# Reordering the first modulation's row sums and last-column matmuls on the tensor engine, with new accumulation start flags in the statistics bank

A Trainium2 kernel in raw Bass, reviewed for correctness before it was run.

## The reference

~~~python
import jax, jax.numpy as jnp
from jax import lax
import numpy as np
import math
D_MODEL = 1024
BATCH = 1
SEQ = 256
DEPTH = 1
HEAD_DIM = 64
D_MIX = D_MODEL
GDN_HEADS = (D_MIX // 2) // HEAD_DIM
GDN_WIDTH = GDN_HEADS * HEAD_DIM
SWA_Q_HEADS = (D_MIX - GDN_WIDTH) // HEAD_DIM
SWA_KV_HEADS = 2
SWA_GROUP = SWA_Q_HEADS // SWA_KV_HEADS
SWA_WIDTH = SWA_Q_HEADS * HEAD_DIM
SWA_KV_WIDTH = SWA_KV_HEADS * HEAD_DIM
WINDOW = 128
CONV_WIDTH = 4
CHUNK = 64
D_FF = ((8 * D_MODEL // 3 + 255) // 256) * 256
PROJ_WIDTH = 4 * GDN_WIDTH + 2 * GDN_HEADS + SWA_WIDTH + 2 * SWA_KV_WIDTH
EPS = 1e-6
def rms_norm(x, w):
    xf = x.astype(jnp.float32)
    y = xf * lax.rsqrt(jnp.mean(xf * xf, axis=-1, keepdims=True) + EPS)
    return (y * w.astype(jnp.float32)).astype(x.dtype)
def l2_norm(x):
    xf = x.astype(jnp.float32)
    return xf * lax.rsqrt(jnp.sum(xf * xf, axis=-1, keepdims=True) + EPS)
def causal_depthwise_conv(x, w):
    return lax.conv_general_dilated(
        x, w.astype(x.dtype), window_strides=(1,), padding=[(CONV_WIDTH - 1, 0)],
        dimension_numbers=('NWC', 'WIO', 'NWC'), feature_group_count=x.shape[-1])
def gated_delta_rule_chunked(q, k, v, g, beta):
    B, T, H, Dk = q.shape
    Dv = v.shape[-1]
    N = T // CHUNK
    def chunks(t):
        t = t.reshape((B, N, CHUNK, H) + t.shape[3:])
        return jnp.moveaxis(t, 3, 1)
    q = chunks(q) * (Dk ** -0.5)
    k, v, g, beta = chunks(k), chunks(v), chunks(g), chunks(beta)
    G = jnp.cumsum(g, axis=-1)
    idx = jnp.arange(CHUNK)
    causal = idx[:, None] >= idx[None, :]
    strict = idx[:, None] > idx[None, :]
    decay = jnp.exp(jnp.where(causal, G[..., :, None] - G[..., None, :], -jnp.inf))
    kb = k * beta[..., None]
    A = jnp.where(strict, jnp.einsum('bhncd,bhnsd->bhncs', kb, k) * decay, 0.0)
    L = A + jnp.eye(CHUNK, dtype=A.dtype)
    rhs = jnp.concatenate([v * beta[..., None], kb * jnp.exp(G)[..., None]], axis=-1)
    sol = lax.linalg.triangular_solve(L, rhs, left_side=True, lower=True, unit_diagonal=True)
    u, w = sol[..., :Dv], sol[..., Dv:]
    qk = jnp.where(causal, jnp.einsum('bhncd,bhnsd->bhncs', q, k) * decay, 0.0)
    q_dec = q * jnp.exp(G)[..., None]
    k_dec = k * jnp.exp(G[..., -1:] - G)[..., None]
    chunk_decay = jnp.exp(G[..., -1])
    xs = tuple(jnp.moveaxis(t, 2, 0) for t in (u, w, qk, q_dec, k_dec, chunk_decay))
    def step(S, inp):
        u_c, w_c, qk_c, qd_c, kd_c, dec_c = inp
        v_new = u_c - jnp.einsum('bhcd,bhde->bhce', w_c, S)
        o = jnp.einsum('bhcd,bhde->bhce', qd_c, S) + jnp.einsum('bhcs,bhse->bhce', qk_c, v_new)
        S = S * dec_c[..., None, None] + jnp.einsum('bhcd,bhce->bhde', kd_c, v_new)
        return S, o
    S0 = jnp.zeros((B, H, Dk, Dv), jnp.float32)
    _, o = lax.scan(step, S0, xs)
    return jnp.transpose(o, (1, 0, 3, 2, 4)).reshape(B, T, H, Dv)
def sliding_window_attention(q, k, v, sinks):
    B, T, Hq, D = q.shape
    NB = T // WINDOW
    qb = q.reshape(B, NB, WINDOW, SWA_KV_HEADS, SWA_GROUP, D)
    def banded(t):
        t = t.reshape(B, NB, WINDOW, SWA_KV_HEADS, D)
        prev = jnp.pad(t, ((0, 0), (1, 0), (0, 0), (0, 0), (0, 0)))[:, :-1]
        return jnp.concatenate([prev, t], axis=2)
    kw, vw = banded(k), banded(v)
    s = jnp.einsum('bnqhgd,bnkhd->bhgnqk', qb, kw).astype(jnp.float32) * (D ** -0.5)
    qi = jnp.arange(WINDOW)[:, None] + WINDOW
    ki = jnp.arange(2 * WINDOW)[None, :]
    dist = (qi - ki).astype(jnp.float32)
    in_window = (qi - ki >= 0) & (qi - ki < WINDOW)
    key_exists = (jnp.arange(NB)[:, None] * WINDOW + ki - WINDOW) >= 0
    mask = in_window[None] & key_exists[:, None, :]
    slopes = 2.0 ** (-8.0 * (jnp.arange(Hq, dtype=jnp.float32) + 1.0) / Hq)
    slopes = slopes.reshape(SWA_KV_HEADS, SWA_GROUP)
    s = s - slopes[:, :, None, None, None] * dist
    s = jnp.where(mask, s, -jnp.inf)
    sink = sinks.astype(jnp.float32).reshape(SWA_KV_HEADS, SWA_GROUP)[None, :, :, None, None, None]
    m = jnp.maximum(jnp.max(s, axis=-1, keepdims=True), sink)
    p = jnp.exp(s - m)
    p = p / (jnp.sum(p, axis=-1, keepdims=True) + jnp.exp(sink - m))
    o = jnp.einsum('bhgnqk,bnkhd->bnqhgd', p.astype(v.dtype), vw)
    return o.reshape(B, T, Hq * D)
def first_inputs(seed: int = 0) -> dict:
    key = jax.random.key(seed)
    ks = jax.random.split(key, 20)
    f32 = jnp.float32
    nrm = lambda k, shape, scale: jax.random.normal(k, shape, f32) * scale
    gain = lambda k, shape: 1.0 + 0.1 * jax.random.normal(k, shape, f32)
    a_init = jax.random.uniform(ks[6], (DEPTH, GDN_HEADS), f32, 1.0, 16.0)
    dt = jnp.exp(jax.random.uniform(ks[7], (DEPTH, GDN_HEADS), f32, np.log(1e-3), np.log(1e-1)))
    return {
        'x': nrm(ks[0], (BATCH, SEQ, D_MODEL), 1.0),
        'c': nrm(ks[1], (BATCH, D_MODEL), 1.0),
        'w_ada': nrm(ks[2], (DEPTH, D_MODEL, 6 * D_MODEL), D_MODEL ** -0.5),
        'b_ada': nrm(ks[3], (DEPTH, 6 * D_MODEL), 0.1),
        'norm1_w': gain(ks[4], (DEPTH, D_MODEL)),
        'w_in': nrm(ks[5], (DEPTH, D_MODEL, PROJ_WIDTH), D_MODEL ** -0.5),
        'conv_w': nrm(ks[8], (DEPTH, CONV_WIDTH, 1, 3 * GDN_WIDTH), CONV_WIDTH ** -0.5),
        'a_log': jnp.log(a_init),
        'dt_bias': dt + jnp.log(-jnp.expm1(-dt)),
        'gdn_norm_w': gain(ks[9], (DEPTH, HEAD_DIM)),
        'q_norm_w': gain(ks[10], (DEPTH, HEAD_DIM)),
        'k_norm_w': gain(ks[11], (DEPTH, HEAD_DIM)),
        'sinks': nrm(ks[12], (DEPTH, SWA_Q_HEADS), 1.0),
        'w_out': nrm(ks[13], (DEPTH, D_MIX, D_MODEL), D_MIX ** -0.5),
        'norm2_w': gain(ks[14], (DEPTH, D_MODEL)),
        'w_gate': nrm(ks[15], (DEPTH, D_MODEL, D_FF), D_MODEL ** -0.5),
        'w_up': nrm(ks[16], (DEPTH, D_MODEL, D_FF), D_MODEL ** -0.5),
        'w_down': nrm(ks[17], (DEPTH, D_FF, D_MODEL), D_FF ** -0.5),
    }
def first_block(x, c, w_ada, b_ada, norm1_w, w_in, conv_w, a_log, dt_bias, gdn_norm_w,
              q_norm_w, k_norm_w, sinks, w_out, norm2_w, w_gate, w_up, w_down):
    B, T, _ = x.shape
    split_sizes = (GDN_WIDTH,) * 4 + (GDN_HEADS,) * 2 + (SWA_WIDTH, SWA_KV_WIDTH, SWA_KV_WIDTH)
    split_points = []
    acc = 0
    for sz in split_sizes[:-1]:
        acc += sz
        split_points.append(acc)
    c_act = jax.nn.silu(c)
    for l in range(DEPTH):
        mod = (c_act @ w_ada[l] + b_ada[l])[:, None, :]
        shift1, scale1, gate1, shift2, scale2, gate2 = jnp.split(mod, 6, axis=-1)
        h = rms_norm(x, norm1_w[l]) * (1.0 + scale1) + shift1
        proj = h @ w_in[l]
        gq, gk, gv, gz, ga, gb, sq, sk, sv = jnp.split(proj, split_points, axis=-1)
        qkv = jax.nn.silu(causal_depthwise_conv(jnp.concatenate([gq, gk, gv], axis=-1), conv_w[l]))
        gq, gk, gv = jnp.split(qkv, 3, axis=-1)
        heads = lambda t: t.reshape(B, T, -1, HEAD_DIM)
        q_g = l2_norm(heads(gq))
        k_g = l2_norm(heads(gk))
        v_g = heads(gv).astype(jnp.float32)
        beta = jax.nn.sigmoid(gb.astype(jnp.float32))
        g = -jnp.exp(a_log[l].astype(jnp.float32)) * jax.nn.softplus(
            ga.astype(jnp.float32) + dt_bias[l].astype(jnp.float32))
        o_g = gated_delta_rule_chunked(q_g, k_g, v_g, g, beta).astype(x.dtype)
        o_g = rms_norm(o_g, gdn_norm_w[l]) * jax.nn.silu(heads(gz))
        o_g = o_g.reshape(B, T, GDN_WIDTH)
        q_s = rms_norm(heads(sq), q_norm_w[l])
        k_s = rms_norm(heads(sk), k_norm_w[l])
        v_s = heads(sv)
        o_s = sliding_window_attention(q_s, k_s, v_s, sinks[l])
        mixed = jnp.concatenate([o_g, o_s], axis=-1) @ w_out[l]
        x = x + gate1 * mixed
        h2 = rms_norm(x, norm2_w[l]) * (1.0 + scale2) + shift2
        ffn = (jax.nn.silu(h2 @ w_gate[l]) * (h2 @ w_up[l])) @ w_down[l]
        x = x + gate2 * ffn
    return x
DEPTH_2 = 2
N_MIXERS = 2
N_HEADS = 16
HEAD_DIM_2 = D_MODEL // N_HEADS
CONV_WIDTH_2 = 3
BRANCHES = ((128, 1), (512, 4), (2048, 16))
NUM_BUCKETS = 32
MAX_DISTANCE = 2048
D_FF_2 = ((8 * D_MODEL // 3 + 255) // 256) * 256
NEG_INF = -1e30
def rms_norm_2(x, g):
    xf = x.astype(jnp.float32)
    y = xf * lax.rsqrt(jnp.mean(xf * xf, axis=-1, keepdims=True) + EPS)
    return (y * g.astype(jnp.float32)).astype(x.dtype)
def t5_bucket(dist):
    exact = NUM_BUCKETS // 2
    df = jnp.maximum(dist, 1).astype(jnp.float32)
    large = exact + (jnp.log(df / exact) / math.log(MAX_DISTANCE / exact)
                     * (NUM_BUCKETS - exact)).astype(jnp.int32)
    large = jnp.minimum(large, NUM_BUCKETS - 1)
    return jnp.where(dist < exact, dist, large)
def short_conv_mixer(h, w_in, conv_k, w_out):
    b, c, u = jnp.split(h @ w_in, 3, axis=-1)
    y = lax.conv_general_dilated(
        c * u, conv_k[:, None, :].astype(u.dtype),
        window_strides=(1,), padding=[(CONV_WIDTH_2 - 1, 0)],
        dimension_numbers=("NWC", "WIO", "NWC"),
        feature_group_count=D_MODEL)
    return (b * y) @ w_out
def dilated_branch(q, k, v, rel_bias, window, dilation):
    bsz, seq, nh, dh = q.shape
    blk = window // dilation
    L = seq // dilation
    nb = -(-L // blk)
    Lp = nb * blk
    def sub(t):
        t = t.reshape(bsz, L, dilation, nh, dh).transpose(0, 2, 1, 3, 4)
        t = jnp.pad(t, ((0, 0), (0, 0), (0, Lp - L), (0, 0), (0, 0)))
        return t.reshape(bsz, dilation, nb, blk, nh, dh)
    def with_prev(t):
        prev = jnp.pad(t, ((0, 0), (0, 0), (1, 0), (0, 0), (0, 0), (0, 0)))[:, :, :-1]
        return jnp.concatenate([prev, t], axis=3)
    qb = sub(q)
    kk = with_prev(sub(k))
    vv = with_prev(sub(v))
    s = jnp.einsum("brnqhd,brnkhd->brnhqk", qb, kk,
                   preferred_element_type=jnp.float32) * (HEAD_DIM_2 ** -0.5)
    qi = jnp.arange(blk)[:, None]
    ki = jnp.arange(2 * blk)[None, :]
    rel = qi + blk - ki
    band = (rel >= 0) & (rel <= blk)
    valid_start = (jnp.arange(nb)[:, None, None] > 0) | (ki >= blk)[None]
    mask = band[None] & valid_start
    bias = rel_bias[t5_bucket(jnp.clip(rel, 0) * dilation)]
    s = s + bias.transpose(2, 0, 1).astype(jnp.float32)
    s = jnp.where(mask[:, None], s, NEG_INF)
    lse = jax.nn.logsumexp(s, axis=-1)
    p = jnp.exp(s - lse[..., None])
    o = jnp.einsum("brnhqk,brnkhd->brnqhd", p.astype(v.dtype), vv,
                   preferred_element_type=jnp.float32)
    o = o.reshape(bsz, dilation, Lp, nh, dh)[:, :, :L]
    o = o.transpose(0, 2, 1, 3, 4).reshape(bsz, seq, nh, dh)
    lse = lse.transpose(0, 1, 2, 4, 3).reshape(bsz, dilation, Lp, nh)[:, :, :L]
    lse = lse.transpose(0, 2, 1, 3).reshape(bsz, seq, nh)
    return o, lse
def dilated_attention_mixer(h, w_qkv, w_out, rel_bias):
    bsz, seq, _ = h.shape
    qkv = (h @ w_qkv).reshape(bsz, seq, 3, N_HEADS, HEAD_DIM_2)
    q, k, v = qkv[:, :, 0], qkv[:, :, 1], qkv[:, :, 2]
    outs, lses = [], []
    for window, dilation in BRANCHES:
        o, l = dilated_branch(q, k, v, rel_bias, window, dilation)
        outs.append(o)
        lses.append(l)
    alpha = jax.nn.softmax(jnp.stack(lses, axis=0), axis=0)
    o = jnp.sum(alpha[..., None] * jnp.stack(outs, axis=0), axis=0)
    return o.reshape(bsz, seq, D_MODEL).astype(h.dtype) @ w_out
def swiglu(h, w_gate, w_up, w_down):
    return (jax.nn.silu(h @ w_gate) * (h @ w_up)) @ w_down
def second_inputs(seed: int = 0) -> dict:
    key = jax.random.key(seed)
    ks = jax.random.split(key, 14)
    n_conv = (DEPTH_2 + 1) // 2
    n_attn = DEPTH_2 // 2
    f32 = jnp.float32
    nrm = lambda k, shape, scale: jax.random.normal(k, shape, f32) * scale
    return {
        "x": nrm(ks[0], (BATCH, SEQ, D_MODEL), 1.0),
        "mix_norm": 1.0 + nrm(ks[1], (DEPTH_2, D_MODEL), 0.05),
        "ffn_norm": 1.0 + nrm(ks[2], (DEPTH_2, D_MODEL), 0.05),
        "final_norm": 1.0 + nrm(ks[3], (D_MODEL,), 0.05),
        "conv_w_in": nrm(ks[4], (n_conv, D_MODEL, 3 * D_MODEL), D_MODEL ** -0.5),
        "conv_kernel": nrm(ks[5], (n_conv, CONV_WIDTH_2, D_MODEL), CONV_WIDTH_2 ** -0.5),
        "conv_w_out": nrm(ks[6], (n_conv, D_MODEL, D_MODEL), D_MODEL ** -0.5),
        "attn_w_qkv": nrm(ks[7], (n_attn, D_MODEL, 3 * D_MODEL), D_MODEL ** -0.5),
        "attn_w_out": nrm(ks[8], (n_attn, D_MODEL, D_MODEL), D_MODEL ** -0.5),
        "rel_bias": nrm(ks[9], (NUM_BUCKETS, N_HEADS), 0.2),
        "ffn_w_gate": nrm(ks[10], (DEPTH_2, D_MODEL, D_FF_2), D_MODEL ** -0.5),
        "ffn_w_up": nrm(ks[11], (DEPTH_2, D_MODEL, D_FF_2), D_MODEL ** -0.5),
        "ffn_w_down": nrm(ks[12], (DEPTH_2, D_FF_2, D_MODEL), D_FF_2 ** -0.5),
    }
def second_block(x, mix_norm, ffn_norm, final_norm, conv_w_in, conv_kernel, conv_w_out,
              attn_w_qkv, attn_w_out, rel_bias, ffn_w_gate, ffn_w_up, ffn_w_down):
    for i in range(DEPTH_2):
        h = rms_norm_2(x, mix_norm[i])
        j = i // N_MIXERS
        if i % N_MIXERS == 0:
            x = x + short_conv_mixer(h, conv_w_in[j], conv_kernel[j], conv_w_out[j])
        else:
            x = x + dilated_attention_mixer(h, attn_w_qkv[j], attn_w_out[j], rel_bias)
        h = rms_norm_2(x, ffn_norm[i])
        x = x + swiglu(h, ffn_w_gate[i], ffn_w_up[i], ffn_w_down[i])
    return rms_norm_2(x, final_norm)
def setup_inputs(seed=0):
    out = dict(first_inputs(seed))
    for name, value in second_inputs(seed + 1).items():
        if name != "x":
            out[name + "_2"] = value
    return out
def reference(
    x, c, w_ada, b_ada, norm1_w, w_in, conv_w, a_log, dt_bias, gdn_norm_w, q_norm_w, k_norm_w,
    sinks, w_out, norm2_w, w_gate, w_up, w_down, mix_norm_2, ffn_norm_2, final_norm_2,
    conv_w_in_2, conv_kernel_2, conv_w_out_2, attn_w_qkv_2, attn_w_out_2, rel_bias_2,
    ffn_w_gate_2, ffn_w_up_2, ffn_w_down_2,
):
    x = first_block(
        x, c, w_ada, b_ada, norm1_w, w_in, conv_w, a_log, dt_bias, gdn_norm_w, q_norm_w,
        k_norm_w, sinks, w_out, norm2_w, w_gate, w_up, w_down,
    )
    return second_block(
        x, mix_norm_2, ffn_norm_2, final_norm_2, conv_w_in_2, conv_kernel_2, conv_w_out_2,
        attn_w_qkv_2, attn_w_out_2, rel_bias_2, ffn_w_gate_2, ffn_w_up_2, ffn_w_down_2,
    )
_drawn_inputs = setup_inputs
def setup_inputs(seed=0):
    import zlib
    import numpy as np
    out = dict(_drawn_inputs(seed))
    spreads = {}
    factors = {'q_norm_w': 3.393, 'k_norm_w': 3.835, 'rel_bias_2': 3.025, 'sinks': 6.881}
    for name, (base, spread) in spreads.items():
        noise = np.random.default_rng([zlib.crc32(name.encode()), seed]).standard_normal(out[name].shape)
        drawn = base * np.exp(spread * noise) if base else spread * noise
        out[name] = __import__('jax').numpy.asarray(drawn.astype(out[name].dtype))
    for name, factor in factors.items():
        out[name] = (out[name] * factor).astype(out[name].dtype)
    return out
~~~

## The kernel before

This version passed the check below.

Parts that the change does not touch are left out, as marked.

~~~python
from contextlib import ExitStack
import numpy as np
import concourse.bass as bass
from concourse import mybir
F32, F32R = mybir.dt.float32, mybir.dt.float32r
ALU, ACT, AX = mybir.AluOpType, mybir.ActivationFunctionType, mybir.AxisListType
P = 128
T = 256
TT = T // P
HALF = P // 2
D = 1024
KD = D // P
FF = 2816
JF = FF // 256
HD = 64
EPS = 1e-6
BIG = 1e30
BLOCK = 2048
RING = 3
OUTPUT_BLOCKS = 4
H_SHIFT, H_ROOM = (32, 0, 32, 0, 32, 0), 96
NEXP = 6
MOVES = (2, 4, 5)
EARLY_BLOCKS = 1
FIRST_WEIGHTS = 2
W_IN, W_OUT = 0, 11
FFN_BASE = [15, 64, 113]
CONV_BASE, CONV_OUT = 48, 60
QKV_BASE, ATT_OUT = 97, 109
N_WEIGHTS = 146
MOD_START = (0, 8, 16, 20, 24)
MOD_COLS = (0, 2048, 4096, 5120)
MOD_TOTAL = MOD_START[-1]
LOOP_W = 14
MOD_AT = ((0, 8), (9, 1), (10, 1), (W_OUT, 2 + EARLY_BLOCKS), (W_OUT + 2, 2), (LOOP_W, 6 - EARLY_BLOCKS)) + tuple((FFN_BASE[0] + 3 * j + 2, 1) for j in (2, 3, 4, 5))
def raw_index(w):
    return w + sum(n for at, n in MOD_AT if at <= w)
STREAM_ORDER = [(raw_index(w), "w", w) for w in range(N_WEIGHTS)]
# ... lines 39 to 41 left out
GATES_LAST = {6: 8, 7: 9, 8: 10, 9: 6, 10: 7}
ROW_OF = {(kind, n): r for r, kind, n in STREAM_ORDER}
LOADS = [(kind, n, ROW_OF[kind, GATES_LAST.get(n, n) if kind == "w" else n])
         for _, kind, n in STREAM_ORDER if kind == "w" or n >= MOD_START[1]]
LOAD_AT = {(kind, n): i for i, (kind, n, _) in enumerate(LOADS)}
# ... lines 47 to 74 left out
STEP = steps_of_pe()
BY_FEATURES = ((0, 0), (0, 1), (1, 0), (1, 1))
BY_TOKENS = ((0, 0), (1, 0), (0, 1), (1, 1))
ROWED = (0, 1, 2, 4)
# ... lines 79 to 88 left out
SLOT = slots()
FORMER = {w: max((v for v in range(w) if SLOT[v] == SLOT[w]), default=None) for w in range(N_WEIGHTS)}
CONSTS = dict(ident=P, headsel=2, ones=1, flip=P, tri=P, future=P, levels=(NEXP + 1) * P, alibi=384)
VECS = dict(c=8, norm1=8, norm2=8, mix0=8, mix1=8, ffn0=8, ffn1=8, final=8, b_ada=48, conv_w=48,
# ... lines 93 to 99 left out
C_AT, N_CONST = columns(CONSTS)
N_FIRST = C_AT["ones"][1]
V_AT, N_VEC = columns(VECS)
BIG_LIST = [(n, "dve") for n in ("kb01", "kb23", "q01", "q23")] + [("eg", "act")] \
    + [(n, "dve") for n in ["v0", "v1", "kt"] + [f"{u}{gi}" for u in ("G", "kk", "qk") for gi in range(4)]
       + ["sk", "sq01", "sq23"]] + [(f"tr{gi}", "act") for gi in range(4)]
BIG_INDEX = {n: i for i, (n, _) in enumerate(BIG_LIST)}
BIG_BANKS = [0, 1, 2] * 2 + [0, 1] + [3, 2, 0, 1] * 3 + [3, 2, 0] + [1, 0, 2, 1]
# ... lines 108 to 254 left out
def build(nc, stream, x_in, consts_in, vectors_in, gab_in, t5_onehot, t5_log, rel_bias, out):
    t5_scratch = nc.dram_tensor("t5_scratch", (16, 384), F32, kind="Internal")
    with ExitStack() as ctx:
        s = Semaphores(lambda name: ctx.enter_context(nc.semaphore(name)))
        ada_landed = [ctx.enter_context(nc.semaphore(f"ada_landed{i}")) for i in range(4)]
        raw_landed = [ctx.enter_context(nc.semaphore(f"raw_landed{i}")) for i in range(RING)]
        def sb(name, shape, dt=F32, stack=ctx):
            return stack.enter_context(nc.sbuf_tensor(name, shape, dt))
# ... lines 263 to 336 left out
        DT = X
# ... lines 338 to 350 left out
        XC = inv_p[:, 512:1536].rearrange("p (g c) -> p g c", g=2)
# ... lines 352 to 373 left out
        acc = ctx.enter_context(nc.psum_tensor("acc", [P, 2048], F32))
        A = [acc[:, 512 * i:512 * (i + 1)] for i in range(4)]
        B = [ctx.enter_context(nc.psum_tensor(f"bank{i}", [P, 512], F32)) for i in range(4, 8)]
        STAT = B[2]
# ... lines 378 to 382 left out
        BIGB = [B[0], B[1], B[3], A[0]]
# ... lines 384 to 432 left out
        def _(sp):
# ... lines 434 to 441 left out
            def load_ada(half, i):
                if half and i < 3:
                    sp.wait_ge(s.ada_used, i + 1)
                elif half:
                    sp.wait_ge(s.rows_summed, 2)
                k, c = 4 * (i % 2), 512 * half + (D if i < 2 else 0)
                rows = ada_raw[i].rearrange("p (k c) -> p k c", k=4)
                if i < 3:
                    sp.dma_start(rows, stream[k:k + 4, :, c:c + 512].rearrange("k p c -> p k c")).then_inc(ada_landed[i], 16)
                    return
                for two, landed in enumerate((ada_landed[3], s.ada_rest_landed)):
                    sp.dma_start(rows[:, 2 * two:2 * two + 2, :],
                                 stream[k + 2 * two:k + 2 * two + 2, :, c:c + 512].rearrange("k p c -> p k c")).then_inc(landed, 16)
            sp.dma_start(x[:, 0:4, :], x_in[:, 0:4, :]).then_inc(s.x_lower_loaded, 16)
            sp.dma_start(x[:, 4:8, :], x_in[:, 4:8, :]).then_inc(s.x_upper_loaded, 16)
# ... lines 457 to 460 left out
            for i in range(4):
                load_ada(1, i)
            sp.wait_ge(ada_landed[2], 32)
            for i in range(2, len(LOADS)):
                load(i)
# ... lines 466 to 527 left out
        def _(act):
# ... lines 529 to 569 left out
            act.wait_ge(s.pool_zeroed, 1)
            act.activation(c_columns[:, :, 0], vecs("c"), ACT.Silu).then_inc(s.c_act, 1)
            act.activation(c_act[:, :], vecs("c"), ACT.Silu).then_inc(s.c_act, 1)
            act.wait_ge(s.consts_loaded, 16)
            squares(0)
            root(0)
            def mod_rows_copy(half, u):
                act.wait_ge(s.ada_used, 3 * half + (3 if u else 2))
                act.activation(mod_rows[half][u], B[u][:, :], ACT.Copy).then_inc(s.rows_copied, 1)
            def first_highs(w, quarters):
                r = weight_load(w)
# ... lines 581 to 628 left out
            def window_queries(w):
                act.wait_ge(s.block_used, w + 1)
                act.activation(qs[:, 2 * (w - 6):2 * (w - 6) + 2, :], two(A[w % 4]), ACT.Copy).then_inc(s.proj_evac, 1)
                act.activation(head_sq[w - 2], A[w % 4], ACT.Square).then_inc(s.head_squared, 1)
            def gates(w):
                act.wait_ge(s.block_used, w + 1)
                act.activation(zT[:, 2 * (w - 9):2 * (w - 9) + 2, :], two(A[w % 4]), ACT.Copy).then_inc(s.proj_evac, 1)
            hi(8)
            feature(5)
# ... lines 638 to 661 left out
            def exps(a, sc, hhs=range(4)):
                st = soft_of(a)
                act.wait_ge(s.negmax_ready, 2 * a + hhs[0] // 2 + 1 if a < 2 else a + 3)
                for hh in hhs:
                    for part, (c0, c1) in enumerate(((0, 256), (256, 384))):
                        act.activation(sc[:, hh, c0:c1], sc[:, hh, c0:c1], ACT.Exp,
                                       bias=st[:, 1, 2 * hh + part:2 * hh + part + 1],
                                       accum_out=st[:, 2, 2 * hh + part:2 * hh + part + 1]).then_inc(s.exp_ready, 1)
                if a < 2 and hhs[-1] == 3:
                    act.activation(st[:, 3, :], st[:, 3, :], ACT.Exp).then_inc(s.exp_ready, 1)
            def divide_first_block(a, sc):
# ... lines 673 to 770 left out
            def turn(n):
                link(act.activation(root_tmp[:, :], ones, ACT.Sqrt))
                for k in range(KD):
                    act.wait_ge(s.x_turned, 4 * (n - 2) + k // 2 + 1)
# ... lines 775 to 780 left out
            def ffn(f, following):
# ... lines 782 to 787 left out
                for j in range(JF):
# ... lines 789 to 802 left out
                    elif 0 < j < JF - 1:
                        hi(gate_block(f, j + 1) + 1)
                    elif j and following:
                        hi(following)
                    silu(f, j, 1)
                    if f != 1 and j in (8, 9):
                        spread(f, j - 8)
                    if j == JF - 1 and following:
                        hi(following + 1)
                    if j:
# ... lines 813 to 855 left out
            ffn(2, None)
            link(act.activation(root_tmp[:, :], ones, ACT.Sqrt))
            def final_root(t):
                act.wait_ge(s.fin_inv, t + 1)
# ... lines 860 to 877 left out
        def _(dve):
# ... lines 879 to 886 left out
            def accumulate(m):
# ... lines 888 to 894 left out
                if part < 2:
                    new = mod_acc_first if k < FIRST_BLOCKS else mod_acc
                    old = mod_acc_first if k <= FIRST_BLOCKS else mod_acc
                    if k == 0:
                        dve.tensor_scalar(new, raw[:, r % RING, :], c_act[:, 0:1], None, ALU.mult).then_inc(s.mod_accumulated, 1)
                    else:
                        dve.scalar_tensor_tensor(out=new, in0=raw[:, r % RING, :], scalar=c_act[:, k:k + 1],
                                                 in1=old, op0=ALU.mult, op1=ALU.add).then_inc(s.mod_accumulated, 1)
                    return
                lower, upper = raw[:, r % RING, 0:BLOCK // 2], raw[:, r % RING, BLOCK // 2:]
                if k == 0:
                    link(dve.tensor_scalar(mod_acc, lower, c_act[:, 0:1], None, ALU.mult))
                else:
                    link(dve.scalar_tensor_tensor(out=mod_acc, in0=lower, scalar=c_act[:, 2 * k:2 * k + 1],
                                                  in1=mod_acc, op0=ALU.mult, op1=ALU.add))
                dve.scalar_tensor_tensor(out=mod_acc, in0=upper, scalar=c_act[:, 2 * k + 1:2 * k + 2],
                                         in1=mod_acc, op0=ALU.mult, op1=ALU.add).then_inc(s.mod_accumulated, 1)
            def modulation(part):
# ... lines 913 to 932 left out
            def first_scales(half):
                c, at = slice(4 * half, 4 * half + 4), 480 + 8 * half
                dve.wait_ge(s.rows_summed, 2 * half + 1)
                link(dve.tensor_tensor(a1[:, c], STAT[:, at:at + 4], b_scale[:, c], ALU.add))
                dve.tensor_tensor(a1[:, c], a1[:, c], vecs("norm1")[:, c], ALU.mult).then_inc(s.mod_ready, 1)
            def first_shifts(half):
                c, at = slice(4 * half, 4 * half + 4), 484 + 8 * half
                dve.wait_ge(s.rows_summed, 2 * half + 2)
                dve.tensor_tensor(mods[:, c], STAT[:, at:at + 4], vecs("b_ada")[:, c], ALU.add).then_inc(s.mod_ready, 1)
                dve.wait_ge(s.mod_ready, 2 * half + 2)
            def h_parts_2():
# ... lines 944 to 968 left out
            dve.wait_ge(s.vectors_loaded, 16)
            dve.wait_ge(s.c_act, 2)
            link(dve.tensor_scalar(qk_w[:, :], vecs("qn_w"), HD ** -0.5, None, ALU.mult))
            link(dve.tensor_copy(sink2[:, :, 0], vecs("sinks")))
# ... lines 973 to 1008 left out
            for w in range(6):
                if w == 5:
                    dve.wait_ge(s.masks_loaded, 16)
                    dve.wait_ge(s.cum_ready, 1)
                    link(dve.tensor_copy(Gs[:, :], STAT[:, 32:48]))
                    dve.tensor_tensor(kds[:, 0, :], STAT[:, 48:56], Gs[:, 0:8], ALU.subtract).then_inc(s.decay_dve, 1)
                lo(w + 2)
                if w < 6:
# ... lines 1017 to 1025 left out
                    for tap in range(1, 4):
                        for mt in range(2):
# ... lines 1028 to 1030 left out
                            ins = dve.scalar_tensor_tensor(out=o, in0=pad[:, mt, tap:tap + 256], scalar=vec[:, cw:cw + 1],
                                                           in1=o, op0=ALU.mult, op1=ALU.add)
                            if tap == 3 and mt == 1:
                                dve.wait_ge(s.dve_step, steps[0])
                                ins.then_inc(s.conv_done, 1)
# ... lines 1036 to 1038 left out
                if w == 1:
                    dve.wait_ge(s.gab_ready, 1)
                    ga = STAT[:, 0:32].rearrange("p (t c) -> p t c", t=TT)
                    v8 = lambda a: a.rearrange("p (t c) -> p t c", t=TT)
                    link(dve.tensor_tensor(v8(gt[:, 6, :]), ga[:, :, 0:8],
# ... lines 1044 to 1066 left out
            def wait_read(name):
                dve.wait_ge(s.big_read_dve, big_reads(BIG_INDEX[name], "dve"))
            two = lambda b: b[:, :].rearrange("p (a b) -> p a b", a=2)
            four = lambda b: b.rearrange("p (i c) -> p i c", i=4)
            lo(8)
# ... lines 1072 to 1074 left out
            dve.wait_ge(s.head_sums, 1)
            link(dve.tensor_scalar(hs[:, 0, :], STAT[:, 64:96], EPS, None, ALU.add))
            dve.reciprocal(hs[:, 1, :], hs[:, 0, :]).then_inc(s.head_inv, 1)
            lo(9)
# ... lines 1079 to 1082 left out
            def row_scale(name, dst, src):
                wait_big(name)
                big_read(name, dve.tensor_tensor(dst, src, two(big(name)), ALU.mult))
            row_scale("kb01", kbT[:, 0:2, :], kT[:, 0:2, :])
            row_scale("kb23", kbT[:, 2:4, :], kT[:, 2:4, :])
# ... lines 1088 to 1108 left out
            def decay(gi):
                t, par = gi // 2, gi % 2
                Gcol = Gs[:, :].rearrange("p (t i two) -> p t i two", t=TT, two=2)[:, t, :, par]
                wait_big(f"G{gi}")
                big_read(f"G{gi}", dve.tensor_tensor(four(DT[:, gi, :]), four(big(f"G{gi}")[:, :]),
# ... lines 1114 to 1126 left out
            dve.wait_ge(s.head_sums, 2)
            link(dve.tensor_scalar(ss[:, 0, :], STAT[:, 96:116], 1.0 / HD, EPS, ALU.mult, ALU.add))
            dve.reciprocal(ss[:, 1, :], ss[:, 0, :]).then_inc(s.head_inv, 1)
            for gi in range(4):
# ... lines 1131 to 1136 left out
            for i, name in enumerate(("sq01", "sq23")):
                wait_big(name)
                big_read(name, dve.scalar_tensor_tensor(out=qs[:, 2 * i:2 * i + 2, :], in0=qs[:, 2 * i:2 * i + 2, :],
                                                        scalar=qk_w[:, :], in1=two(big(name)), op0=ALU.mult, op1=ALU.mult))
            for gi in range(4):
                dve.wait_ge(s.x_masked, gi + 1)
# ... lines 1143 to 1229 left out
            dve.wait_ge(s.r_ready, 1)
            v4 = lambda ap, par: ap.rearrange("p (i two e) -> p i two e", two=2, e=HD)[:, :, par, :]
            for par in range(2):
                dve.tensor_tensor(v4(r1, par), v4(vb[:, 1, :], par), B[par][:, 0:256].rearrange("p (i e) -> p i e", e=HD),
# ... lines 1234 to 1240 left out
            for i in range(2):
                dve.wait_ge(s.o_rows, i + 1)
                o = oT[:, 2 * i:2 * i + 2, :]
                link(dve.scalar_tensor_tensor(out=o, in0=o, scalar=vecs("gdn_w"), in1=two(B[i]), op0=ALU.mult, op1=ALU.mult))
                dve.wait_ge(s.gates_ready, 1)
                dve.tensor_tensor(o, o, zT[:, 2 * i:2 * i + 2, :], ALU.mult).then_inc(s.o_gated, 1)
# ... lines 1247 to 1307 left out
            def ffn(f, following):
# ... lines 1309 to 1314 left out
                for j in range(JF):
                    if j:
                        lo(down_block(f, j - 1))
                    if f == 0 and j in (2, 3, 4, 5):
                        accumulate(MOD_START[3] + j - 2)
                    if f == 0 or j:
# ... lines 1321 to 1326 left out
                    if 0 < j < JF - 1:
                        lo(gate_block(f, j + 1) + 1)
                    elif j and following:
                        lo(following)
                    product(f, j, 1)
                    if f == 0 and j == 7:
                        modulation(3)
                    if j:
# ... lines 1335 to 1340 left out
            for i in range(4):
# ... lines 1342 to 1348 left out
                dve.wait_ge(s.block_used, STEP[w + 1])
                link(dve.tensor_tensor(two(c_sb), two(conv_banks[i % 2][1]), both(rrow2[:, :]), ALU.mult))
                lo(w + 5)
                dve.wait_ge(s.block_used, STEP[w + 2])
                cu_in = cu[:, :, 2:T + 2]
                dve.tensor_tensor(cu_in, two(c_sb), two(conv_banks[i % 2][2]), ALU.mult).then_inc(s.cu_ready, 1)
                dve.wait_ge(s.cu_ready, i + 1)
                for tap in range(3):
                    for mt in range(2):
# ... lines 1358 to 1362 left out
                        else:
                            link(dve.scalar_tensor_tensor(out=yb[:, mt, :], in0=cu[:, mt, tap:tap + T], scalar=vec[:, ck:ck + 1],
                                                          in1=yb[:, mt, :], op0=ALU.mult, op1=ALU.add))
                link(dve.tensor_tensor(yb, yb, two(conv_banks[i % 2][0]), ALU.mult))
                dve.tensor_tensor(yb, yb, both(rrow[:, :]), ALU.mult).then_inc(s.by_ready, 1)
                lo(w + 6)
# ... lines 1369 to 1377 left out
            for i in range(5):
# ... lines 1379 to 1399 left out
                if i < 4:
                    dve.wait_ge(s.block_used, STEP[w + 1])
                    dve.tensor_tensor(k2[:, i % 2, :, :], two(A[1]), both(rrow[:, :]), ALU.mult).then_inc(s.qk_scaled, 1)
                    lo(w + 6)
                if i:
# ... lines 1405 to 1443 left out
        def _(pe):
            def mm(o, l, r, start, stop):
                return pe.matmul(o, l, r, start=start, stop=stop, skip_group_check=True)
            def by_halves(o, l, r, start, stop):
                for par in range(2):
                    half = slice(HALF * par, HALF * par + HALF)
                    ins = mm(o[half, :], l[:, half], r, start, stop)
                return ins
            def three(o, wh, wl, xh, xl, first, last):
                mm(o, wh, xh, first, False)
                mm(o, wh, xl, False, False)
                return mm(o, wl, xh, False, last)
            def column_half(w, bank, ks):
                if ks[0] == 4:
                    pe.wait_ge(s.lo_ready, w + 1)
                wh = high_of(w)
                wl = low_of(w)
                for k in ks:
# ... lines 1462 to 1464 left out
                    for mt in range(2):
                        c = slice(P * mt, P * mt + P)
                        ins = three(bank[:, 256 * mt:256 * mt + 256], wh[:, k, c], wl[:, k, c], h_hi[:, k, :], h_lo[:, k, :],
                                    k == 0 and mt == 0, k == KD - 1)
                if ks[-1] == KD - 1:
                    ins.then_inc(s.block_used, 1)
            def column_block(w, bank, n=None, halfway=None, between=None, ahead=2):
# ... lines 1472 to 1476 left out
                for k, mt in order:
                    if n is not None and mt == 0:
                        if k == ahead and between is not None:
                            between()
                        pe.wait_ge(s.h_lo_ready, 8 * n + k + 1)
                    if halfway is not None and mt == 1 and k == 0:
                        halfway()
                    c = slice(P * mt, P * mt + P)
                    ins = three(bank[:, 256 * mt:256 * mt + 256], wh[:, k, c], wl[:, k, c], h_hi[:, k, :], h_lo[:, k, :],
                                k == 0 and mt == 0, k == KD - 1)
                ins.then_inc(s.block_used, 1)
            def row_block(w, oh_, ol_, k0, first=False, n=None, tiles=range(KD)):
                pe.wait_ge(s.lo_ready, w + 1)
                wh, wl = high_of(w), low_of(w)
                for m in tiles:
                    c = slice(P * (m % 2), P * (m % 2) + P)
                    for k in range(2):
                        ins = three(acc[:, 256 * m:256 * m + 256], wh[:, 4 * k + m // 2, c], wl[:, 4 * k + m // 2, c],
                                    oh_[:, k0 + k, :], ol_[:, k0 + k, :], first and k == 0 and m % 2 == 0, False)
                    if n is not None and m % 2 and m < KD - 1:
                        ins.then_inc(s.acc_tile_done, 1)
                    if n is not None and m in (5, 6):
                        square_sums(n, 2 * m - 10)
                        square_sums(n, 2 * m - 9)
                if tiles[-1] == KD - 1:
                    ins.then_inc(s.block_used, 1)
            def token_rows(w, oh_, ol_, k0, banks, order=BY_FEATURES, first=False, r=None, halfway=None, before_last=None):
                pe.wait_ge(s.lo_ready, w + 1)
                for i, (c, t) in enumerate(order):
                    if i == 2 and halfway is not None:
                        halfway()
                    if i == 3 and before_last is not None:
                        before_last()
                    tok = slice(P * t, P * t + P)
                    bank = banks[2 * c + t] if SLOT[w] == 2 else banks[2 * c + t].rearrange("p (a b) -> p a b", a=2)
                    for k in range(2):
                        oh, ol = oh_[:, k0 + k, tok], ol_[:, k0 + k, tok]
                        wh, wl = row_pieces((w_hi, w_hi2), w, k, c), row_pieces((w_lo, w_lo2), w, k, c)
                        mm(bank, oh, wh, first and k == 0, False)
                        mm(bank, oh, wl, False, False)
                        ins = mm(bank, ol, wh, False, False)
                    if r is not None and i < 3:
                        ins.then_inc(s.acc_tile_done, 1)
                ins.then_inc(s.block_used, 1)
            def turn(n, half):
                pe.wait_ge(s.xt_done, 4 * (n - 2) + 2 * half + 2)
                for k in range(4 * half, 4 * half + 4):
                    for t in range(TT):
                        ins = pe.transpose(turned(n, k)[:, P * t:P * t + P], xt[:, t, P * k:P * k + P], ident)
                    if k % 2:
                        ins.then_inc(s.x_turned, 1)
            def square_sums(n, m):
                pe.wait_ge(s.squared, 8 * n + m + 1)
                for t in range(TT):
                    ins = by_halves(B[3][:, t:t + 1], nt[:, m, P * t:P * t + P], ones, m == 0 and t == 0, m == KD - 1)
                return ins
            def sums(n, m0=0):
                for m in range(m0, KD):
                    ins = square_sums(n, m)
                ins.then_inc(s.sumsq_ready, 1)
            def rstd(n):
                pe.wait_ge(s.rms_ready, n + 1)
                for t in range(TT):
                    ins = mm(B[3][:, 256 + P * t:256 + P * t + P], rms[:, t:t + 1].broadcast_to([P, P]), ident, True, True)
                ins.then_inc(s.rstd_ready, 1)
            two = lambda b: b[:, :].rearrange("p (a b) -> p a b", a=2)
            def ada(half, i):
                pe.wait_ge(ada_landed[i], 16 * (half + 1))
                if half and i % 2 == 0:
                    pe.wait_ge(s.rows_copied, 1 + i // 2)
                for k in range(4):
                    ins = mm(B[i // 2][32 * k:32 * k + 32, :], c_columns[:, 4 * (i % 2) + k, :],
                             ada_raw[i][:, 512 * k:512 * k + 512], i % 2 == 0, i > 0)
                ins.then_inc(s.ada_used, 1)
            def row_sums(half, u):
                pe.wait_ge(s.rows_copied, 2 * half + u + 1)
                if half + u:
                    pe.wait_ge(s.mod_ready, 2 * half + u)
                for j in range(4):
                    at = 480 + 8 * half + 4 * u + j
                    ins = by_halves(STAT[:, at:at + 1], mod_rows[half][u][:, P * j:P * j + P], ones, j == 0, u == 0)
                if u == 0:
                    ins.then_inc(s.rows_summed, 1)
            def last_columns(half):
                for k in range(4):
                    if k % 2 == 0:
                        pe.wait_ge(s.ada_rest_landed if k else ada_landed[3], 16 * (half + 1))
                    for j in range(4):
                        at = 484 + 8 * half + j
                        ins = by_halves(STAT[:, at:at + 1], ada_raw[3][:, 512 * k + P * j:512 * k + P * j + P],
                                        c_act[:, 4 + k:5 + k], False, k == 3)
                ins.then_inc(s.rows_summed, 1)
            def warm(n, bank=A[3]):
                for _ in range(n):
                    mm(bank, zero_r[:, 0:P], zero_r[:, :], True, True)
            pe.wait_ge(s.pool_zeroed, 2)
            warm(20)
            pe.wait_ge(s.consts_loaded, 16)
            sums(0)
            pe.wait_ge(s.c_act, 2)
            ada(0, 0)
            rstd(0)
            warm(4)
            ada(0, 1)
            warm(3)
            row_sums(0, 0)
            warm(2)
            ada(0, 2)
            warm(3)
            row_sums(0, 1)
            warm(1)
            last_columns(0)
            warm(6)
            column_half(0, A[0], range(4))
            ada(1, 0)
            column_half(1, A[1], range(2))
            ada(1, 1)
            column_half(1, A[1], range(2, 4))
            row_sums(1, 0)
            ada(1, 2)
            warm(3)
            row_sums(1, 1)
            last_columns(1)
            warm(4)
            def modulation(part, columns=range(16)):
                pe.wait_ge(s.mod_accumulated, MOD_START[part + 1] - MOD_START[1])
                for j in columns:
                    ins = by_halves(mod_bank[part][:, 480 + j:481 + j], mod_accs[part][:, P * j:P * j + P], ones, True, True)
                if columns[-1] == (15, 15, 7, 7)[part]:
                    ins.then_inc(s.mod_summed, 1)
            def head_sums(src, tiles, col, width):
                for t in range(TT):
                    for i in range(tiles):
                        o = STAT[:, col + t * width + 2 * i:col + t * width + 2 * i + 2]
                        ins = by_halves(o, src(i, t), headsel, True, True)
                return ins
            def wait_bank(w):
                v = w - 4
                if 0 <= v < 6:
                    pe.wait_ge(s.pad_ready, v + 1)
                elif v >= 6:
                    pe.wait_ge(s.proj_evac, v - 5)
            def project(w, halfway=None):
                wait_bank(w)
                if w < 2:
                    column_half(w, A[w], range(4, KD))
                else:
                    column_block(w, A[w % 4], halfway=halfway)
            for w in range(6):
                project(w)
                if w == 0:
                    pe.wait_ge(s.gab_lo, 1)
                    for k in range(KD):
                        a, b = gab_wh[:, 16 * k:16 * k + 16], gab_wl[:, 16 * k:16 * k + 16]
                        ins = three(B[0][0:16, 0:T], a, b, h_hi[:, k, :], h_lo[:, k, :], k == 0, k == KD - 1)
                    ins.then_inc(s.gab_product, 1)
                    pe.wait_ge(s.t5_loaded, 48)
                    mm(B[1][0:16, 0:384], rb[:, :], oh, True, True).then_inc(s.t5_psum, 1)
                if w == 1:
                    pe.wait_ge(s.gab_copied, 1)
                    for t in range(TT):
                        ins = pe.transpose(STAT[:, 16 * t:16 * t + 16], gabT[:, P * t:P * t + P], ident[0:16, 0:16])
                    ins.then_inc(s.gab_ready, 1)
                if w == 4:
                    pe.wait_ge(s.masks_loaded, 16)
                    pe.wait_ge(s.gate_done, 1)
                    for t in range(TT):
                        mm(STAT[:, 32 + 8 * t:40 + 8 * t], tri, g[:, 8 * t:8 * t + 8], True, True)
                    mm(STAT[:, 48:56], ones.broadcast_to([P, P]), g[:, 0:8], True, True).then_inc(s.cum_ready, 1)
            def before(name):
                at = BIG_INDEX[name]
                former = [u for u in range(at) if BIG_BANKS[u] == BIG_BANKS[at]]
                if not former and BIG_BANKS[at] == 3:
                    pe.wait_ge(s.head_squared, 7)
                if former:
# ... lines 1652 to 1742 left out
            def scores(a, bank, q, k):
                for b in range(2):
                    for hh in (2 * b, 2 * b + 1):
                        if a == 1:
                            pe.wait_ge(s.scores_biased, hh + 1)
                        elif a > 0:
                            pe.wait_ge(s.ptrans_copied, 4 * a - 4 + hh + 1)
                    for own in (True, False):
                        for hh in (2 * b, 2 * b + 1):
                            r = slice(64 * (hh % 2), 64 * (hh % 2) + 64)
# ... lines 1753 to 1756 left out
            def transposes(a, bank, sc, perm):
                for hh in range(4):
# ... lines 1759 to 1761 left out
                    if a == 0:
                        pe.wait_ge(s.scores_biased, 4 + hh + 1)
                    elif a == 1 and hh == 0:
                        pe.wait_ge(s.pv_lo, 1)
                    for i in range(3):
                        ins = pe.transpose(bank[hh][:, P * i:P * i + P], sc[:, hh, P * i:P * i + P], perm)
                    ins.then_inc(s.ptrans_ready, 1)
            def values(a, bank, pT, v, out=None):
# ... lines 1770 to 1774 left out
                for hh in range(4):
                    pe.wait_ge(s.ptrans_copied, 4 * a + hh + 1)
                    o = out[64 * (hh % 2):64 * (hh % 2) + 64, 256 * (hh // 2):256 * (hh // 2) + 256]
                    mm(o[:, 0:P], v(0, hh), pT[:, hh, 256:384], True, True)
                    mm(o[:, P:T], v(0, hh), pT[:, hh, 0:P], True, False)
                    ins = mm(o[:, P:T], v(1, hh), pT[:, hh, P:2 * P], False, True)
                ins.then_inc(s.pv_ready, 1)
            swa_q = lambda a: (lambda i: qs[:, 2 * a + i, :])
# ... lines 1783 to 1788 left out
            def chosen_rows(p):
                for par in range(2):
                    src = XT[:, 2 * p:2 * p + 2, :].rearrange("p g (i two c) -> p (g i) two c", two=2, c=P)[:, :, par, :]
                    ins = mm(B[2 + p][HALF * par:HALF * par + HALF, :].rearrange("p (q c) -> p q c", c=P),
                             second_ident[:, :], src, True, True)
# ... lines 1794 to 1876 left out
            for h in range(8):
                e = slice(HD * h, HD * h + HD)
                ins = by_halves(B[0][:, e], inv_of(h, 0), vb[:, 0, e], True, True)
            ins.then_inc(s.u_ready, 1)
            pe.wait_ge(s.pv_lo, 2)
# ... lines 1882 to 1901 left out
            for h in range(8):
                e = slice(HD * h, HD * h + HD)
                ins = by_halves(B[0][:, e], inv_of(h, 1), r1[:, e], True, True)
            ins.then_inc(s.vn_ready, 1)
            row_block(W_OUT, h_hi, h_lo, 4, first=True, tiles=range(6, 8))
            pe.wait_ge(s.vn_copied, 1)
            for h in range(8):
                r = slice(64 * (h % 2), 64 * (h % 2) + 64)
                i = h // 2
                mm(B[h % 2][r, P * i:P * i + P], vn[:, HD * h:HD * h + HD], qk_of(h, 1), h < 2, False)
            for h in range(8):
                r = slice(64 * (h % 2), 64 * (h % 2) + 64)
                i = h // 2
                ins = mm(B[h % 2][r, P * i:P * i + P], S1[r, HD * i:HD * i + HD], qdT[r, i, :], False, True)
            ins.then_inc(s.o1_ready, 1)
            row_block(W_OUT + 1, h_hi, h_lo, 6, tiles=range(0, 4))
            pe.wait_ge(s.o_squared, 1)
            for t in range(TT):
                for i in range(4):
                    ins = by_halves(B[2][:, 8 * t + 2 * i:8 * t + 2 * i + 2], osq[:, i, P * t:P * t + P], headsel, True, True)
            ins.then_inc(s.o_sums, 1)
            row_block(W_OUT + 1, h_hi, h_lo, 6, tiles=range(4, 6))
# ... lines 1924 to 1941 left out
            def gate_up(f, j, t, after_two=None):
# ... lines 1943 to 1947 left out
                if f + j:
                    pe.wait_ge(s.hid_ready, TT * (JF * f + j - 1) + t + 1)
                tok, bank = slice(P * t, P * t + P), two(B[t])
                for k in range(KD):
                    if j + t == 0:
                        if k == 2 and after_two is not None:
                            after_two()
                        pe.wait_ge(s.h_lo_ready, 8 * n + k + 1)
                    mm(bank, high[:, k, tok], wh[:, k, :, :], k == 0, False)
                    mm(bank, high[:, k, tok], wl[:, k, :, :], False, False)
                    ins = mm(bank, low[:, k, tok], wh[:, k, :, :], False, k == KD - 1)
                ins.then_inc(s.block_used, 1)
            def turn_hid(f, j):
# ... lines 1961 to 1983 left out
            def ffn(f):
# ... lines 1985 to 1994 left out
                for j in range(1, JF):
                    gate_up(f, j, 0)
                    if j == 1:
                        turn_hid(f, 0)
                    if f == 0 and j == 7:
                        modulation(3, range(8))
                    if f != 1 and j in (8, 9):
                        spread(f, j - 8)
                    gate_up(f, j, 1)
                    if f + j == 1 and j == 1:
                        pe.wait_ge(s.xt_copied, 4)
                    pe.wait_ge(s.hid_lo_ready, JF * f + j)
# ... lines 2007 to 2028 left out
            for i in range(5):
# ... lines 2030 to 2033 left out
                if i < 4:
# ... lines 2035 to 2041 left out
                    for t in range(TT):
                        tok = slice(P * t, P * t + P)
                        for k in range(KD):
                            ins = three(A[2][:, 256 * t:256 * t + 256], h_hi[:, k, tok], h_lo[:, k, tok], wh[:, k, :], wl[:, k, :],
                                        k == 0 and t == 0, k == KD - 1)
                    ins.then_inc(s.block_used, 1)
                else:
# ... lines 2049 to 2069 left out
            pe.wait_ge(s.xt_done, 4 * 4 + 1)
            warm(3, A[0])
            pe.wait_ge(s.fin_rms, 2)
            mm(A[0][:, 0:P], rms[:, 1:2].broadcast_to([P, P]), ident, True, True).then_inc(s.row_spread, 1)
            turn_rows(0, 1)
def shape_constants():
# ... lines 2076 to 2086 left out
    c[:, C_AT["headsel"][0] + 1] = np.arange(P) >= 64
    c[:, C_AT["ones"][0]] = 1.0
    k = np.arange(256)[None, :]
    dist = i + 128 - k
# ... lines 2091 to 2103 left out
def lay_out(v):
# ... lines 2105 to 2155 left out
    for name, a in (("gdn_w", v["gdn_norm_w"][0]), ("qn_w", v["q_norm_w"][0]), ("kn_w", v["k_norm_w"][0])):
        put(name, np.tile(a, 2)[:, None])
# ... lines 2158 to 2171 left out
def kernel(**inputs):
    import concourse.bacc as bacc
    from concourse.bass_utils import run_bass_kernel_spmd
    nc = bacc.Bacc("TRN2", target_bir_lowering=False, num_devices=1)
    arrays = {k: np.ascontiguousarray(a) for k, a in lay_out({k: np.asarray(a) for k, a in inputs.items()}).items()}
    args = {k: nc.dram_tensor(k, a.shape, mybir.dt.from_np(a.dtype), kind="ExternalInput").ap() for k, a in arrays.items()}
    out = nc.dram_tensor("out", (P, KD, T), F32, kind="ExternalOutput").ap()
# ... lines 2179 to 2183 left out
~~~

## The change

The opening modulation is partly computed by small matmuls that accumulate columns in the STAT bank. The change splits `last_columns` into two halves, so the pair of weight rows that lands first is consumed before `row_sums(half, 1)`, while the scalar engine is still copying rows. The accumulation start moves to the first matmul of `last_columns(half, 0)`, and `row_sums(half, 1)` now adds to the same columns. One k step of `column_half(1, ...)` is also moved, so that useful work replaces several warm-up matmuls.

~~~diff
--- before.py
+++ after.py
@@ -1553,20 +1553,20 @@
                 if half + u:
                     pe.wait_ge(s.mod_ready, 2 * half + u)
                 for j in range(4):
                     at = 480 + 8 * half + 4 * u + j
-                    ins = by_halves(STAT[:, at:at + 1], mod_rows[half][u][:, P * j:P * j + P], ones, j == 0, u == 0)
+                    ins = by_halves(STAT[:, at:at + 1], mod_rows[half][u][:, P * j:P * j + P], ones, j == 0 and u == 0, u == 0)
                 if u == 0:
                     ins.then_inc(s.rows_summed, 1)
-            def last_columns(half):
-                for k in range(4):
-                    if k % 2 == 0:
-                        pe.wait_ge(s.ada_rest_landed if k else ada_landed[3], 16 * (half + 1))
+            def last_columns(half, two):
+                pe.wait_ge(s.ada_rest_landed if two else ada_landed[3], 16 * (half + 1))
+                for k in (2 * two, 2 * two + 1):
                     for j in range(4):
                         at = 484 + 8 * half + j
                         ins = by_halves(STAT[:, at:at + 1], ada_raw[3][:, 512 * k + P * j:512 * k + P * j + P],
-                                        c_act[:, 4 + k:5 + k], False, k == 3)
-                ins.then_inc(s.rows_summed, 1)
+                                        c_act[:, 4 + k:5 + k], k == 0 and j == 0, k == 3)
+                if two:
+                    ins.then_inc(s.rows_summed, 1)
             def warm(n, bank=A[3]):
                 for _ in range(n):
                     mm(bank, zero_r[:, 0:P], zero_r[:, :], True, True)
             pe.wait_ge(s.pool_zeroed, 2)
@@ -1581,24 +1581,26 @@
             warm(3)
             row_sums(0, 0)
             warm(2)
             ada(0, 2)
-            warm(3)
+            warm(2)
+            last_columns(0, 0)
             row_sums(0, 1)
             warm(1)
-            last_columns(0)
-            warm(6)
+            last_columns(0, 1)
+            warm(5)
             column_half(0, A[0], range(4))
             ada(1, 0)
             column_half(1, A[1], range(2))
             ada(1, 1)
-            column_half(1, A[1], range(2, 4))
+            column_half(1, A[1], range(2, 3))
             row_sums(1, 0)
             ada(1, 2)
+            column_half(1, A[1], range(3, 4))
+            last_columns(1, 0)
+            row_sums(1, 1)
+            last_columns(1, 1)
             warm(3)
-            row_sums(1, 1)
-            last_columns(1)
-            warm(4)
             def modulation(part, columns=range(16)):
                 pe.wait_ge(s.mod_accumulated, MOD_START[part + 1] - MOD_START[1])
                 for j in columns:
                     ins = by_halves(mod_bank[part][:, 480 + j:481 + j], mod_accs[part][:, P * j:P * j + P], ones, True, True)
~~~

## The check

The check is the build for the chip, then a run in the instruction-level simulator with its race detector on. The run must end, and the outputs must be finite and agree with the reference within bounds. The ways it can end:

A. it passes
B. a data race: two accesses to the same memory (SBUF, PSUM or DRAM) that nothing orders, a PSUM bank conflict among them
C. a semaphore race: a wait that different increments can meet, or an increment or clear that is not ordered with a wait and can change what the wait sees
D. deadlock or hang: instructions wait on each other for ever, whether the build finds the cycle, the simulator stops, or the run times out
E. NaN or inf turns up in an output or on the way
F. wrong values: finite, but they differ from the reference by more than the check allows
G. a read of memory that was never written or still holds another tile's data, or an access out of bounds
H. the build refuses the kernel: no space, an operand or instruction that the hardware rules do not allow, or a check of the builder such as low-precision accumulation
I. the chip stops the program with an error

## The review, before the run

**Start flags.** `row_sums(h, 0)` starts at `j == 0 and u == 0`, which clears the written bits of the STAT bank. It then overwrites columns 480..483 (488..491 for half 1). `last_columns(h, 0)` starts at `k == 0 and j == 0` on 484 (492). Its j = 1..3 find clear bits and overwrite, and k = 1 accumulates. `row_sums(h, 1)` has no start and adds to the same four columns. `last_columns(h, 1)` adds k = 2, 3. `by_halves` repeats the start on both partition halves, so all four quadrants are cleared. Clearing bits keeps the data in 480..483. The sums are right.

**Semaphore counts.** `rows_summed` still rises four times: `row_sums(0,0)`, `last_columns(0,1)`, `row_sums(1,0)`, `last_columns(1,1)`. The waits of `first_scales` (1, 3) and `first_shifts` (2, 4) keep their meaning.

**Reload of `ada_raw[3]`.** SP waits for `rows_summed` ≥ 2. That count comes after the last read, in `last_columns(0, 1)`. Safe.

**DMA landings.** Rows k = 0, 1 are covered by `ada_landed[3]` and k = 2, 3 by `ada_rest_landed`, at 16 and then 32. Safe.

**Deadlock.** `row_sums(1, 0)` needs `rows_copied` 3 and `mod_ready` 2, both produced from earlier PE work. `ada(1, 2)` comes before `row_sums(1, 1)`, which needs `rows_copied` 4. Moving `column_half(1, A[1], range(3, 4))` later adds no dependency to `row_sums(1, 0)`. No cycle is visible.

**`column_half` split.** `range(2, 3)` then `range(3, 4)` keeps k order in A[1]. Warm-ups use A[3] and `ada` uses B[0] and B[1], so nothing intervenes in A[1].

**STAT bank between PE and DVE: least trusted.** After `row_sums(0, 0)` raises `rows_summed` to 1, DVE runs `first_scales(0)`, which reads `STAT[:, at:at + 4]` at 480..483. In the old order the next PE write to STAT was `row_sums(0, 1)`, guarded by `pe.wait_ge(s.mod_ready, 2 * half + u)`, here `mod_ready` ≥ 1. That columns 484..487 are disjoint from 480..483 shows the wait protects the bank rather than the bytes.

Now `last_columns(0, 0)` writes STAT 484..487 before that wait. From `row_sums(0, 0)` to that write, PE performs these steps:
- `warm(2)`, which has no wait.
- `ada(0, 2)`, which waits only on `ada_landed[2]`, because `half` is 0.
- `warm(2)`, which has no wait.
- The wait on `ada_landed[3]` ≥ 16.

Both waits are on DMA completions, and the half-0 branch of `load_ada` waits for nothing from DVE. No path leads from the DVE read to the PE write. The new write also carries a start flag, which acts on the whole 2 KiB bank. The Trainium skill's PSUM page says a TensorE write and a VectorE read in one bank and quadrant collide even at disjoint columns, and that the chip does not arbitrate.

Half 1 repeats the pattern. `first_scales(1)` reads 488..491 after `rows_summed` 3, and `last_columns(1, 0)` writes 492..495 without waiting for `mod_ready` 3. The visible waits before it are DMA landings and `rows_copied`. `column_half` may also wait on half-0 h pieces, which need only `mod_ready` 1 and 2.

In time the gap is probably wide: two warms, four 512-column matmuls and two more warms, against a very short DVE read. A detector that looks only at actual overlap, or only at bytes, could stay silent. One that asks for ordering per bank will report it. The repair is to wait for `mod_ready` ≥ 2·half + 1 in `last_columns(half, 0)`.

**Other classes.** Shapes and operands match the old calls. All columns read are written first, so no NaN is expected.

Chances: A 0.20, B 0.71, C 0.02, D 0.01, E 0.01, F 0.02, G 0.01, H 0.01, I 0.01.

Forecast: B

## The result

The version failed with a data race.

~~~text
PsumBankConflict: PSUM bank conflict (core 0): PE WRITE(bank6) and the earlier DVE READ(bank6) both use PSUM bank 6, partitions 0-31, and nothing orders them: the earlier instruction is DVE instruction #15 and engine PE is only synchronized with DVE instructions through #6. Two engines may not access one 2048-byte PSUM bank within the same 32-partition quadrant at the same time, reads included and whether or not their bytes overlap (here partitions 0-127 on DVE and 0-63 on PE): the bank is one single-ported RAM per partition and the hardware does not arbitrate. On trn2 the NEFF runs to completion and NRT reports TRAINIUM_NC_ERROR_TYPE_PSUM_COLLISION (NRT_EXEC_COMPLETED_WITH_ERR, code 1004), a colliding read can return corrupted data and a colliding Activation or DVE write is mostly dropped; measured for every pairing of a PE write, an Activation read or write and a DVE read or write in one block, clean across quadrants and across banks. Order the two with a semaphore wait, or put them on different banks. (neuron-cc's scheduler fences such pairs, in a pass concourse does not run; Tile serializes the accesses to each PSUM bank.)
Prior Instruction I-1773 : DVE TensorTensor wait:S[rows_summed]>=1 out=[dt.float32@a1_set:[[8, 128], [1, 4]]] in=[dt.float32@bank6_set+480:[[512, 128], [1, 4]], dt.float32@b_scale_set:[[8, 128], [1, 4]]] op=AluOpType.add  update:S[dve_step]++1
Current Instruction I-3438 :  PE Matmult wait:S[ada_landed3]>=16 out=[dt.float32@bank6_set+484:[[512, 64], [1, 1]]] in=[dt.float32@c_act_sb_set+4:[[8, 128], [1, 1]], dt.float32@keys_queries_set:[[3072, 128], [1, 64]]] start_tensor_calc=True stop_tensor_calc=False tile_size=(128, 64) tile_position=(0, 0) 
~~~

## The repair

A later version passed the same check. Against the failing version:

~~~diff
--- before.py
+++ after.py
@@ -1553,18 +1553,19 @@
                 if half + u:
                     pe.wait_ge(s.mod_ready, 2 * half + u)
                 for j in range(4):
                     at = 480 + 8 * half + 4 * u + j
                     ins = by_halves(STAT[:, at:at + 1], mod_rows[half][u][:, P * j:P * j + P], ones, j == 0 and u == 0, u == 0)
                 if u == 0:
                     ins.then_inc(s.rows_summed, 1)
             def last_columns(half, two):
                 pe.wait_ge(s.ada_rest_landed if two else ada_landed[3], 16 * (half + 1))
+                pe.wait_ge(s.mod_ready, 2 * half + 1)
                 for k in (2 * two, 2 * two + 1):
                     for j in range(4):
                         at = 484 + 8 * half + j
                         ins = by_halves(STAT[:, at:at + 1], ada_raw[3][:, 512 * k + P * j:512 * k + P * j + P],
                                         c_act[:, 4 + k:5 + k], k == 0 and j == 0, k == 3)
                 if two:
                     ins.then_inc(s.rows_summed, 1)
             def warm(n, bank=A[3]):
                 for _ in range(n):
~~~

## Why

The fault is an unordered pair of accesses to one PSUM bank. `STAT = B[2]`, and the `B` list is built from `bank{i}` for i from 4 to 7, so STAT is bank6 in the message.

The earlier access is DVE's. Its wait is `S[rows_summed]>=1`, and it reads four columns at `bank6_set+480`. That is the first `tensor_tensor` of `first_scales(0)`: `at` = 480 + 8·0, read as `STAT[:, at:at + 4]`.

The later access is PE's. Its wait is `S[ada_landed3]>=16`, its output is one column at 484 on 64 partitions, and `start_tensor_calc=True`. That is the first matmul of `last_columns(0, 0)`: k = 0, j = 0, lower half of `by_halves`.

Before the change, the next PE write to STAT after `row_sums(0, 0)` was `row_sums(0, 1)`. Its guard is `pe.wait_ge(s.mod_ready, 2 * half + u)`, which is `mod_ready` ≥ 1. The second operation of `first_scales(0)` raises that count, and it reads the `a1` that the first one wrote. `last_columns(0)` came after `row_sums(0, 1)` and so had the order without a wait of its own.

The change moves the first half of that work in front of the guard:

~~~
warm(2)
last_columns(0, 0)
row_sums(0, 1)
~~~

After the increment of `rows_summed` to 1, PE passes only `ada_landed[2]` (in `ada(0, 2)`) and `ada_landed[3]` before the new write. Both are DMA landings. The half-0 branch of `load_ada` makes SP wait for nothing, so nothing in the code shown ties them to the DVE read. No earlier wait of PE can help, because the DVE read itself waits for `row_sums(0, 0)`. This is why the tool finds PE "only synchronized with DVE instructions through #6" while the read is #15.

The columns are disjoint, 480..483 against 484..487. The message states that two engines may not access one bank and quadrant at the same time, "whether or not their bytes overlap". DVE uses partitions 0-127 and PE 0-63, so quadrants are shared; the report names 0-31.

The repair is one line in `last_columns`: `pe.wait_ge(s.mod_ready, 2 * half + 1)`. For half 0 it waits for `mod_ready` ≥ 1, which follows the DVE read. For half 1 it waits for `mod_ready` ≥ 3, which follows `first_scales(1)`. This is real ordering between the two engines, so it cures the race. It adds no cycle on half 0: the wait shown in `first_scales(0)` is for `rows_summed` 1, which PE has already raised, `last_columns(0, 0)` raises no semaphore, and the next PE step, `row_sums(0, 1)`, waits for the same value. For `two` = 1 the wait is redundant, since `row_sums(half, 1)` has by then waited for the same value.

The repair leaves the new start flags, the split into two halves, the smaller warm-ups and the moved step of `column_half(1, ...)` as they were. The later version passed with all of them, so none of them needed changing to pass the check.

The report shown is for half 0. `last_columns(1, 0)` has the same shape, but part of `column_half` is left out, so whether half 1 alone would have been reported is not settled. What DVE instruction #6 is, and how much time the new wait costs, is not shown either.

## On a chip

It can do harm when the two accesses meet in time: the Trainium skill's PSUM page reports that a TensorE write and a VectorE read of one bank and quadrant raise a collision error, disjoint columns included, and that colliding reads mostly get wrong data, less of it for smaller footprints. The first four columns of `a1` could then be wrong. Whether the accesses actually overlap on a chip is not shown; two warm matmuls, `ada(0, 2)` and two more warm matmuls lie between `row_sums(0, 0)`, which releases the read, and the new write.

## The review in hindsight

The review forecast B and named the exact pair. The step that decided it was to ask what the wait in `row_sums(half, 1)` was for. Columns 480..483 and 484..487 are disjoint, so `pe.wait_ge(s.mod_ready, 2 * half + u)` could only be guarding the bank.

It then listed every step of PE from `row_sums(0, 0)` to the new write and found only DMA waits. It followed those back to the half-0 branch of `load_ada`, which waits for nothing from DVE. The repair it proposed, `mod_ready` ≥ 2·half + 1, is the value the later version uses. It placed that wait in `last_columns(half, 0)`, while the later version puts it in both halves, where the second is redundant.

Its reserve, that a detector might look only at bytes or at actual overlap in time, did not come true. The checker asked for ordering per bank and quadrant.

## What to carry to other kernels

When work is moved ahead of a wait, list everything that the wait ordered, including later instructions that relied on it without a wait of their own. Between two engines, order in PSUM is owed per bank and 32-partition quadrant, reads included, so a wait of one engine for another is not superfluous merely because the columns are disjoint. For each moved PE write, name the last DVE access and the last ACT access to that bank before it, and the semaphore value that proves each finished; where the only wait is on a DMA landing, check whether the engine that issued the DMA had first waited, directly or through other waits, for that access.
